# A change to a kernel

A Trainium2 kernel in raw Bass. Each change is traced through the code before it is run; then its result is given, and at the end why.

## The inputs

From the reference program:

~~~python
D_MODEL = 1024
BATCH = 1
SEQ = 512
DEPTH = 2
CONV_WIDTH = 3
HEAD_DIM = 64
N_HEADS = D_MODEL // HEAD_DIM
N_KV_GROUPS = 4
HEADS_PER_GROUP = N_HEADS // N_KV_GROUPS
N_BRANCH = 3
N_KV_SLOTS = 2 * N_BRANCH
CMP_BLOCK = 32
CMP_STRIDE = 16
CMP_HIDDEN = 256
SLC_BLOCK = 64
N_SELECT = 16
WINDOW = 512
Q_BLOCK = 128
FORCE_BONUS = 1000.0
ROPE_THETA = 10000.0
N_GROUPS = 4
EXPERTS_PER_GROUP = 8
N_EXPERTS = N_GROUPS * EXPERTS_PER_GROUP
TOP_K_INNER = 2
D_EXPERT = D_MODEL // 2
DISPATCH_ROWS = 256
RMS_EPS = 1e-6
kernel_name = 'hybrid_shortconv_nsa_hmoe'
_drawn_inputs = setup_inputs
def setup_inputs(seed: int = 0) -> dict:
    key = jax.random.key(seed)
    ks = iter(jax.random.split(key, 32))
    f32 = jnp.float32
    def nrm(shape, scale):
        return jax.random.normal(next(ks), shape, f32) * scale
    d = D_MODEL
    n_a = DEPTH // 2
    n_b = DEPTH - n_a
    gd = N_KV_GROUPS * HEAD_DIM
    qd = N_HEADS * HEAD_DIM
    cin = CMP_BLOCK * HEAD_DIM
    return {
        'x': nrm((BATCH, SEQ, d), 1.0),
        'positions': jnp.tile(jnp.arange(SEQ, dtype=jnp.int32)[None, :], (BATCH, 1)),
        'norm_mix': 1.0 + nrm((DEPTH, d), 0.02),
        'norm_ffn': 1.0 + nrm((DEPTH, d), 0.02),
        'conv_w_in': nrm((n_a, d, 3 * d), d ** -0.5),
        'conv_w': nrm((n_a, CONV_WIDTH, d), CONV_WIDTH ** -0.5),
        'conv_w_out': nrm((n_a, d, d), d ** -0.5),
        'norm_kv': 1.0 + nrm((d,), 0.02),
        'w_kv': nrm((d, N_KV_SLOTS * gd), d ** -0.5),
        'cmp_pos_k': nrm((CMP_BLOCK, HEAD_DIM), 0.1),
        'cmp_w1_k': nrm((cin, CMP_HIDDEN), cin ** -0.5),
        'cmp_w2_k': nrm((CMP_HIDDEN, HEAD_DIM), CMP_HIDDEN ** -0.5),
        'cmp_pos_v': nrm((CMP_BLOCK, HEAD_DIM), 0.1),
        'cmp_w1_v': nrm((cin, CMP_HIDDEN), cin ** -0.5),
        'cmp_w2_v': nrm((CMP_HIDDEN, HEAD_DIM), CMP_HIDDEN ** -0.5),
        'attn_w_in': nrm((n_b, d, qd + N_BRANCH * N_HEADS), d ** -0.5),
        'attn_w_out': nrm((n_b, qd, d), qd ** -0.5),
        'router_group_w': nrm((DEPTH, d, N_GROUPS), d ** -0.5),
        'router_group_b': nrm((DEPTH, N_GROUPS), 0.01),
        'router_expert_w': nrm((DEPTH, d, N_EXPERTS), d ** -0.5),
        'router_expert_b': nrm((DEPTH, N_EXPERTS), 0.01),
        'expert_w_gate': nrm((DEPTH, N_EXPERTS, d, D_EXPERT), d ** -0.5),
        'expert_w_up': nrm((DEPTH, N_EXPERTS, d, D_EXPERT), d ** -0.5),
        'expert_w_down': nrm((DEPTH, N_EXPERTS, D_EXPERT, d), D_EXPERT ** -0.5),
        'norm_final': 1.0 + nrm((d,), 0.02),
    }
def setup_inputs(seed=0):
    import zlib
    import numpy as np
    out = dict(_drawn_inputs(seed))
    spreads = {}
    factors = {'norm_kv': 6.137,
     'cmp_pos_k': 6.974,
     'router_group_b': 24.514,
     'norm_final': 8.478,
     'cmp_pos_v': 6.065}
    for name, (base, spread) in spreads.items():
        noise = np.random.default_rng([zlib.crc32(name.encode()), seed]).standard_normal(out[name].shape)
        drawn = base * np.exp(spread * noise) if base else spread * noise
        out[name] = __import__('jax').numpy.asarray(drawn.astype(out[name].dtype))
    for name, factor in factors.items():
        out[name] = (out[name] * factor).astype(out[name].dtype)
    return out
~~~

## The kernel

This version passes the check below. Parts that the changes do not touch are left out, as marked.

~~~python
import math
from contextlib import ExitStack
import concourse.bass as bass
from concourse import mybir
ALU = mybir.AluOpType
ACT = mybir.ActivationFunctionType
AX = mybir.AxisListType
F32 = mybir.dt.float32
F32R = mybir.dt.float32r
BF16 = mybir.dt.bfloat16
I32 = mybir.dt.int32
U32 = mybir.dt.uint32
P = 128
S = 512
D = 1024
NT = S // P
NK = D // P
EPS = 1e-6
NEG = -1e30
HD = 64
NH = 16
NG = 4
HPG = NH // NG
NBR = 3
CMP = 32
STRIDE = 16
NCMP = (S - CMP) // STRIDE + 1
NBLK = 32
HID = 256
NJ = CMP // 2
SCALE = HD ** -0.5
MAGIC = 12582912.0
# ... lines 33 to 35 left out
G = 4
EPG = 8
E = G * EPG
F = D // 2
KF = F // P
C = 64
N_OVF = 2 * S // C
# ... lines 43 to 46 left out
NR = 18
ORDER = ((0, 1, 2, 3, 4, 5, 6, 7, 12, 13, 14, 15, 8, 9, 10, 11, 16, 17),
# ... lines 49 to 52 left out
GS = PAIR * C
HK = NK // 2
NCH = E + N_OVF
NTK = 2 * NT
class Chain:
    def __init__(self, eng, sem, base=0):
        self.eng, self.sem, self.n, self.base = eng, sem, 0, base
    def step(self, ins):
        self.n += 1
        ins.then_inc(self.sem, 1)
        self.eng.wait_ge(self.sem, self.base + self.n)
class Mem:
    pass
def program(nc, a, out):
    with ExitStack() as ctx:
        m = Mem()
        m.a, m.out = a, out
        def sb(name, shape, dt=F32):
            return ctx.enter_context(nc.sbuf_tensor(name, shape, dt))
        def sem(name):
            return ctx.enter_context(nc.semaphore(name))
# ... lines 74 to 80 left out
        m.ident = sb("ident", [P, P])
        m.identb = sb("identb", [P, P], BF16)
        m.before = sb("before", [P, P], BF16)
        m.ones = sb("ones", [P, P], BF16)
        m.iota = sb("iota", [P, S])
# ... lines 86 to 89 left out
        m.part = sb("part", [P, 1])
# ... lines 91 to 93 left out
        m.banks = ctx.enter_context(nc.psum_tensor("ps", [P, 8, 512], F32))
        m.ps = [m.banks[:, i, :] for i in range(8)]
# ... lines 96 to 122 left out
def moe_memory(nc, m, L, ctx):
    m.load[L] = [m.sem(f"load{L}_{q}") for q in range(NR)]
    m.raw2 = ctx.enter_context(nc.sbuf_tensor(f"raw2_{L}", [P, NR0 - NPIECE, PIECE], F32))
    m.slot = ctx.enter_context(nc.sbuf_tensor(f"m{L}_slot", [P, NT, 2], F32))
def right(nc, ctx, *specs):
    return [ctx.enter_context(nc.sbuf_tensor(name, shape, dt, side="right")) for name, shape, dt in specs]
def overlay(nc, side, *specs):
    with ExitStack() as ctx:
        return [ctx.enter_context(nc.sbuf_tensor(name, shape, dt, side=side)) for name, shape, dt in specs]
# ... lines 132 to 137 left out
def setup(nc, m):
# ... lines 139 to 141 left out
    with nc.Block() as block:
# ... lines 143 to 147 left out
        def _(pool):
            pool.memset(m.ident[:], 0.0).then_inc(filled, 1)
            pool.memset(m.ones[:], 1.0).then_inc(filled, 1)
            pool.iota(m.iota[:], [[1, S]], base=0, channel_multiplier=0,
                      allow_small_or_imprecise_dtypes=True).then_inc(filled, 1)
            pool.iota(m.part[:], [[1, 1]], base=0, channel_multiplier=1,
                      allow_small_or_imprecise_dtypes=True).then_inc(filled, 1)
            pool.wait_ge(filled, 4)
            pool.affine_select(out=m.ident[:], in_=m.ident[:], compare_op=ALU.not_equal, fill=1.0, base=0,
                               pattern=[[-1, P]], channel_multiplier=1).then_inc(filled, 1)
            pool.affine_select(out=m.before[:], in_=m.ones[:], compare_op=ALU.is_gt, fill=0.0, base=0,
                               pattern=[[1, P]], channel_multiplier=-1).then_inc(filled, 1)
            pool.wait_ge(filled, 6)
            pool.tensor_copy(m.identb[:], m.ident[:]).then_inc(m.ready, 1)
            pool.wait_ge(m.ready, 1)
        @block.vector
        def _(dve):
            dve.wait_ge(filled, 4)
            for i in range(NTK):
                c = dve.tensor_scalar(m.token[:, i // 2, i % 2:i % 2 + 1], m.part[:], float(P * (i // 2) + 1), None, ALU.add)
            c.then_inc(m.coded, 1)
            dve.wait_ge(m.coded, 1)
class Norm:
    def __init__(self, m, name, n):
        self.m, self.n = m, n
        self.sq, self.ms, self.rt = m.sem(name + "_squares"), m.sem(name + "_mean"), m.sem(name + "_root")
        self.own, self.xn = m.sem(name + "_own"), m.sem(name + "_normed")
        self.tr = m.sem(name + "_transposed")
# ... lines 176 to 185 left out
    def vector_root(self, dve, t):
        m = self.m
        self.steps = self.steps or Chain(dve, self.own)
        own, ms, rs, tmp = self.steps, m.ss[:, 4 + t:5 + t], m.rstd[:, self.n, t:t + 1], m.ss[:, 8:9]
        dve.wait_ge(self.rt, t + 1)
        own.step(dve.reciprocal(rs, rs))
        own.step(dve.scalar_tensor_tensor(out=tmp, in0=rs, scalar=rs, in1=ms, op0=ALU.mult, op1=ALU.mult))
        own.step(dve.scalar_tensor_tensor(out=rs, in0=tmp, scalar=1.5, in1=rs, op0=ALU.add, op1=ALU.mult))
# ... lines 194 to 196 left out
    def tensor(self, pe, xn):
        for t in range(NT):
            pe.wait_ge(self.xn, t + 1)
            for k in range(NK):
                tr = pe.transpose(self.m.ps[k][:, t * P:(t + 1) * P], xn[:, t, k * P:(k + 1) * P], self.m.ident[:])
                if t == NT - 1:
                    tr.then_inc(self.tr, 1)
def conv_mixer(nc, m, r, hT, u, csb, y):
    a = m.a
    CW = 256
    NCH = D // CW
    with ExitStack() as ctx:
        def sb(name, shape, dt=F32):
            return ctx.enter_context(nc.sbuf_tensor(name, shape, dt))
# ... lines 211 to 220 left out
        s_ev = [m.sem("c_hT_act"), m.sem("c_hT_dve")]
# ... lines 222 to 241 left out
        def _(act):
            act.activation(m.rstd[:, 4, 0:1], m.part[:], ACT.Sqrt)
# ... lines 244 to 247 left out
            for k in range(0, NK, 2):
                act.wait_ge(nrm.tr, k + 1)
                act.activation(hT[:, k, :], m.ps[k][:], ACT.Copy, scale=gain[:, k:k + 1]).then_inc(s_ev[0], 1)
# ... lines 251 to 260 left out
        def _(dve):
# ... lines 262 to 271 left out
            for k in range(1, NK, 2):
                dve.wait_ge(nrm.tr, k + 1)
                dve.tensor_scalar(hT[:, k, :], m.ps[k][:], gain[:, k:k + 1], None, ALU.mult).then_inc(s_ev[1], 1)
# ... lines 275 to 290 left out
        def _(pe):
            nrm.tensor(pe, xn)
            for j in range(NK):
# ... lines 294 to 296 left out
                for i, c in enumerate((1, 2, 0)):
                    pe.wait_ge(s_win[n % 2][c], 16 * (n // 2 + 1))
                    for k in range(NK):
                        if j == 0 and i == 0:
                            pe.wait_ge(s_ev[k % 2], k // 2 + 1)
                        mm = pe.matmul(m.ps[3 * (j % 2) + i][:],
                                       win[:, n % 2, k, c, (j % 2) * P:(j % 2 + 1) * P], hT[:, k, :],
                                       start=(k == 0), stop=(k == NK - 1))
                    mm.then_inc(s_proj, 1)
            pe.wait_ge(s_wout, 16)
            pe.wait_ge(s_gated, NK)
            r.tensor(pe, gated, wout)
PIECES = (("expert_w_gate", 0), ("expert_w_up", 0), ("expert_w_gate", 1), ("expert_w_up", 1),
          ("expert_w_down", 0), ("expert_w_down", 1))
def ring(m, L, p):
    slot = ORDER[L][p % NR]
    if slot >= NR0:
        return m.raw3[:, slot - NR0, :]
    return m.raw[:, slot, :] if slot < NPIECE else m.raw2[:, slot - NPIECE, :]
def load_piece(sp, m, L, p, e):
    name, half = PIECES[p % NPIECE]
    rows = "e (h p k) n -> h e p (k n)" if name == "expert_w_down" else "e (p h k) n -> h e p (k n)"
    w = m.a[name][L].rearrange(rows, p=P, h=2)[half]
    w = w[e] if isinstance(e, int) else w[bass.ds(e, 1)].rearrange("e p n -> (e p) n")
    sp.dma_start(ring(m, L, p), w).then_inc(m.load[L][p % NR], 16)
def prefetch(sp, m, L, pieces):
    for p in pieces:
        load_piece(sp, m, L, p, p // NPIECE)
def by_k(x):
    return x.rearrange("p (q k) -> p k q", k=NK)
def by_k_out(x):
    return x.rearrange("p (k q) -> p k q", k=NK)
class Router:
    def __init__(self, nc, m, L, keep, tmp):
        self.nc, self.m, self.L = nc, m, L
        def sb(ctx, name, shape, dt=F32):
            side = "right" if ctx is keep else "left"
            return ctx.enter_context(nc.sbuf_tensor(f"r{L}_{name}", shape, dt, side=side))
        def sem(name):
            return m.sem(f"r{L}_{name}")
        self.wr, self.bias, self.lg = sb(tmp, "wr", [P, NK, NL]), sb(tmp, "bias", [P, NL]), sb(tmp, "lg", [P, NL])
        self.el, self.t32, self.falling = sb(tmp, "el", [P, E]), sb(tmp, "t32", [P, E]), sb(tmp, "falling", [P, E])
        self.oh, self.slot = sb(tmp, "oh", [P, 2, NT, E]), sb(tmp, "slot", [P, NT, E])
        self.late, self.gain = sb(tmp, "late", [P, NT, E]), sb(tmp, "gain", [P, NK])
        self.gp = sb(keep, "gp", [P, NK])
        self.inc = sb(keep, "inc", [P, E])
        self.gl, self.gexp = sb(keep, "gl", [P, NT, G]), sb(keep, "gexp", [P, NT, G])
        self.top = sb(keep, "top", [P, 2, NT])
        self.w = sb(keep, "w", [P, 4, NT])
        self.tabf = sb(keep, "tabf", [1, N_OVF + 1])
        self.rhot, self.chot, self.ctok, self.cwts = overlay(
            nc, "right", (f"r{L}_rhot", [P, NTK, C], F32R), (f"r{L}_chot", [P, NTK, NCH], F32),
            (f"r{L}_ctok", [P, NTK, NCH], F32R), (f"r{L}_cwts", [P, NTK, NCH], F32))
        self.coded = sb(keep, "coded", [P, NTK * (C + 3 * NCH)])
        self.idx, self.tok = sb(keep, "idx", [P, NCH // PAIR], U32), sb(keep, "tok", [P, NCH])
        self.rows = sb(keep, "rows", [P, 2, D])
        self.pos, self.col = sb(tmp, "pos", [P, 2, NTK]), sb(tmp, "col", [P, NCH])
        self.far = sb(tmp, "far", [P, NCH])
# ... lines 355 to 361 stand in the diff
        self.s_sq, self.s_ms, self.s_rt, self.s_xn = sem("squares"), sem("mean"), sem("root"), sem("normed")
        self.s_tr, self.s_ev = [sem("turned_low"), sem("turned_high")], [sem("hT_act"), sem("hT_dve")]
        self.s_wg = sem("weights_scaled")
        self.s_lg, self.s_one, self.s_rank, self.s_slots = sem("logits"), sem("onehot"), sem("ranks"), sem("slots_ready")
        self.s_ge, self.s_e = sem("exp_ready"), sem("exp_done")
        self.s_hot, self.s_tok, self.s_idx = sem("places_coded"), sem("tokens_found"), sem("indices")
        self.s_out, self.s_rows, self.s_zero = [sem("x_out_even"), sem("x_out_odd")], [sem("rows_even"), sem("rows_odd")], sem("rows_zeroed")
        self.s_cw, self.s_root = sem("weights_coded"), sem("rms_inverted")
        self.s_w, self.s_gb, self.s_own, self.s_own2 = sem("weights_in"), sem("gain_in"), sem("own"), sem("own_tail")
        self.s_table, self.s_places = sem("overflow_table"), sem("places_read")
        self.n = 1 + 2 * L
    def work(self, place):
        half = NK * S // 2
        self.xn = place[:, 0:half].rearrange("p (b d) -> p b d", b=2)
        self.hT = place[:, half:2 * half].rearrange("p (b k q) -> p b k q", b=2, k=NK)
    def sync_weights(self, sp):
        a, L = self.m.a, self.L
        with self.nc.allow_non_contiguous_dma(reason="router weights are 1% of the bytes"):
            sp.dma_start(self.wr[:, :, 0:G], a["router_group_w"][L].rearrange("(k p) g -> p k g", p=P)).then_inc(self.s_w, 16)
            sp.dma_start(self.wr[:, :, G:], a["router_expert_w"][L].rearrange("(k p) g -> p k g", p=P)).then_inc(self.s_w, 16)
            sp.dma_start(self.gp[:], a["norm_ffn"][L].rearrange("(p k) -> p k", k=NK)).then_inc(self.s_gb, 16)
            sp.dma_start(self.gain[:], a["norm_ffn"][L].rearrange("(k p) -> p k", p=P)).then_inc(self.s_w, 16)
            sp.dma_start(self.bias[:, 0:G], a["router_group_b"][L:L + 1, :].broadcast_to([P, G])).then_inc(self.s_w, 16)
            sp.dma_start(self.bias[:, G:], a["router_expert_b"][L:L + 1, :].broadcast_to([P, E])).then_inc(self.s_w, 16)
# ... lines 386 to 411 stand in the diff
                if t2 == t:
# ... lines 413 to 422 stand in the diff
                    if k == NK - 1:
                        mm.then_inc(self.s_o, 1)
                    if k == 1 and h == 0 and t:
                        turn(t - 1, 1)
                    if k == 1 and h == 1:
                        turn(t, 0)
                if h == 0 and t:
                    logits(t - 1, 1)
# ... lines 431 to 438 stand in the diff
                           start=(t == 0), stop=(t == NT - 1))
        mm.then_inc(self.s_rank, 1)
        pe.wait_ge(self.s_hot, 1)
        self.tensor_table(pe, m.ps[4], self.rhot[:], self.ctok[:], 1).then_inc(self.s_tok, 1)
    def tensor_table(self, pe, bank, rows, cols, halves):
        for i in range(NTK):
            for u in range(halves):
                mm = pe.matmul(bank[u * C:(u + 1) * C, 0:NCH], rows[:, i, :], cols[:, i, :],
                               start=(i == 0), stop=(i == NTK - 1))
        return mm
# ... lines 449 to 455 stand in the diff
            act.wait_ge(self.s_ms, t + 1)
            act.activation(m.rstd[:, self.n, t:t + 1], m.ss[:, 4 + t:5 + t], ACT.Sqrt, scale=-2.0).then_inc(self.s_rt, 1)
        def moved(t):
            act.wait_ge(self.s_tr[0], t + 1)
            if t >= 2:
                act.wait_ge(self.s_lg, t - 1)
            act.activation(self.hT[:, t % 2, 0:4, :].rearrange("p k q -> p (k q)"), m.ps[4][:], ACT.Copy
                           ).then_inc(self.s_ev[0], 1)
        def normed(t):
            act.wait_ge(self.s_root, t + 1)
            act.activation(by_k_out(self.xn[:, t % 2, :]), by_k(m.x[:, t, :]), ACT.Copy,
                           scale=m.rstd[:, self.n, t:t + 1]).then_inc(self.s_xn, 1)
        for t in range(NT):
            moved(t)
            squares(t)
            normed(t)
        act.wait_ge(self.s_ge, 1)
        act.activation(self.gexp[:], self.gl[:], ACT.Exp).then_inc(self.s_e, 1)
        act.activation(self.w[:, 1, :], self.w[:, 0, :], ACT.Exp).then_inc(self.s_e, 1)
    def first_rows(self, pool):
        pool.wait_ge(self.s_o, 1)
        pool.memset(self.rows[:], 0.0).then_inc(self.s_zero, 1)
        pool.wait_ge(self.s_zero, 1)
    def gather(self, pool, q):
        pool.indirect_dma_start(out=self.rows[:, q % 2, :], out_offset=None, in_=self.m.rows_x[self.L][:, :],
                                in_offset=bass.IndirectOffsetOnAxis(ap=self.idx[:, q:q + 1], axis=0),
                                bounds_check=S - 1, oob_is_err=False).then_inc(self.s_rows[q % 2], 16)
# ... lines 483 to 492 stand in the diff
            dve.tensor_scalar(ms, m.ss[:, t:t + 1], -0.5 / D, -0.5 * EPS, ALU.mult, ALU.add).then_inc(self.s_ms, 1)
            dve.wait_ge(self.s_rt, t + 1)
            own.step(dve.reciprocal(rs, rs))
# ... lines 496 to 506 stand in the diff
                                              op0=ALU.is_equal, op1=ALU.mult))
            own.step(dve.tensor_reduce(self.c1[:, 0:1], scratch, AX.X, ALU.max))
        def choose(t):
            dve.wait_ge(self.s_lg, t + 1)
            own.step(dve.scalar_tensor_tensor(out=self.lg[:], in0=m.ps[6][:, t * NL:(t + 1) * NL],
                                              scalar=m.rstd[:, self.n, t:t + 1], in1=self.bias[:],
                                              op0=ALU.mult, op1=ALU.add))
            gl, neg = self.lg[:, 0:G], self.t4[:, 1, :]
            first_max(gl, G, self.c1[:, 1:2], self.t4[:, 0, :])
            own.step(dve.tensor_scalar(neg, self.t4[:, 0, :], self.c1[:, 0:1], NEG, ALU.not_equal, ALU.mult))
# ... lines 517 to 523 stand in the diff
                if k == 0:
# ... lines 525 to 536 stand in the diff
                              ).then_inc(self.s_wg, 1)
            dve.wait_ge(self.s_wg, 1)
        def slots():
            rank = m.ps[7][:, 0:NT * E].rearrange("p (t e) -> p t e", t=NT)
            cnt = m.ps[7][:, NT * E:(NT + 1) * E]
            ovn, begin = self.ovn[:], self.begin[:]
            def each(x):
# ... lines 544 to 559 stand in the diff
            own.step(c)
            dve.tensor_reduce(m.slot[:].rearrange("p t k -> p k t"), self.oh[:], AX.X, ALU.add).then_inc(self.s_slots, 1)
            dve.wait_ge(self.s_slots, 1)
        def table():
            slot = m.slot[:].rearrange("p t k -> p (t k)")
            col, row = self.pos[:, 0], self.pos[:, 1]
            own.step(dve.tensor_scalar(col, slot, 0.5 - C / 2, MAGIC * C, ALU.add, ALU.add))
            own.step(dve.tensor_scalar(col, col, MAGIC * C, None, ALU.subtract))
            own.step(dve.tensor_tensor(row, slot, col, ALU.subtract))
            dve.tensor_tensor(self.chot[:], self.col[:].unsqueeze(1).broadcast_to([P, NTK, NCH]),
                              col.unsqueeze(2).broadcast_to([P, NTK, NCH]), ALU.is_equal).then_inc(self.s_own, 1)
            own.n += 1
            own.step(dve.tensor_tensor(self.rhot[:], m.iota[:, 0:C].unsqueeze(1).broadcast_to([P, NTK, C]),
                                       row.unsqueeze(2).broadcast_to([P, NTK, C]), ALU.is_equal))
            dve.tensor_tensor(self.ctok[:], self.chot[:], m.token[:].rearrange("p t k -> p (t k)").unsqueeze(2)
                              .broadcast_to([P, NTK, NCH]), ALU.mult).then_inc(self.s_hot, 1)
            found = m.ps[4][0:C, 0:NCH]
            far = self.far[0:C, :]
            dve.wait_ge(self.s_tok, 1)
            own.step(dve.tensor_scalar(far, found, 0.5, FAR, ALU.is_lt, ALU.mult))
            for u in range(PAIR):
                dve.scalar_tensor_tensor(out=self.idx[u * C:(u + 1) * C, :], in0=found[:, u::PAIR], scalar=-1.0,
                                         in1=far[:, u::PAIR], op0=ALU.add, op1=ALU.add).then_inc(self.s_idx, 1)
        constants()
        for t in range(NT):
            add(t, 0)
            if t:
# ... lines 587 to 595 stand in the diff
        choose(NT - 1)
        slots()
        table()
    def vector_tail(self, dve):
        m, w = self.m, self.w
        own = Chain(dve, self.s_own2)
        dve.wait_ge(self.s_e, 2)
        own.step(dve.tensor_reduce(w[:, 2, :], self.gexp[:], AX.X, ALU.add))
        own.step(dve.tensor_scalar(w[:, 3, :], w[:, 1, :], 1.0, None, ALU.add))
        own.step(dve.tensor_tensor(w[:, 2, :], w[:, 2, :], w[:, 3, :], ALU.mult))
        own.step(dve.reciprocal(m.wts[:, :, 0], w[:, 2, :]))
# ... lines 607 to 612 stand in the diff
        own.step(dve.tensor_reduce(self.tabf[:, 1:], self.tab, AX.X, ALU.add))
        own.step(dve.tensor_scalar(self.tabf[:], self.tabf[:], float(E - 1), None, ALU.min))
        own.step(dve.tensor_copy(m.ovf_e[:], self.tabf[:]))
        dve.tensor_copy(m.novf[:], self.inc[0:1, E - 1:E]).then_inc(self.s_table, 1)
        for u in range(2):
            own.step(dve.tensor_scalar(self.tok[u * C:(u + 1) * C, :], m.ps[4][0:C, 0:NCH], 1.0, None, ALU.subtract))
        dve.nop().then_inc(self.s_places, 1)
def may_wait(eng, s, v):
    if not isinstance(v, int) or v > 0:
        eng.wait_ge(s, v)
def experts(nc, m, L, r):
    with ExitStack() as ctx:
        def sb(name, shape, dt=F32):
            return ctx.enter_context(nc.sbuf_tensor(f"e{L}_{name}", shape, dt))
        def sem(name):
            return m.sem(f"e{L}_{name}")
        m.raw3 = sb("raw3", [P, NR - NR0, PIECE])
        rows = r.rows
        xT = sb("xT", [P, 2, NK, GS])
        r.tab = xT[0:1, 0, :, :].rearrange("p k s -> p (k s)")[:, 0:N_OVF * E].rearrange("p (j e) -> p j e", e=E)
        sg_hid = sb("sg_hid", [P, F])
        hid, sg = sg_hid[0:C, :], sg_hid[C:P, :]
        hT = sb("hT", [P, KF, C])
        yhi, ylo = sb("yhi", [P, NY, 512], F32R), sb("ylo", [P, NY, 512], F32R)
        pick = sb("pick", [P, PAIR, S], F32R)
        wtab = sb("wtab", [P, NCH])
        gb = r.coded[:, 0:D]
        s_xt, s_xev = sem("x_transposed"), sem("x_evicted")
        s_used = sem("weights_used")
        s_sg, s_hid = sem("silu"), sem("hidden")
        s_ht, s_hev = sem("h_transposed"), sem("h_evicted")
        s_wt, s_wtab = sem("weight_table"), sem("weight_table_copied")
        s_yhi, s_ylo, s_pick = sem("y_high"), sem("y_low"), sem("picked")
        s_comb, s_add = sem("combined"), sem("added")
        s_last, s_sum = sem("last_combined"), sem("last_added")
        s_gb, s_y, s_out = sem("gain_in"), sem("scaled"), sem("out")
        s_olo, s_end_hi, s_end_lo = sem("overflow_low"), sem("end_high"), sem("end_low")
        ps_gu, ps_h, ps_y, ps_t = m.ps[0], m.ps[3], m.ps[4], m.ps[6]
        ps_c = ((m.ps[1], m.ps[2]), (m.ps[5], m.ps[7]))
        load = m.load[L]
        wait = may_wait
        nrm = Norm(m, f"e{L}_next", 4 if L else 2)
        next_xn = m.qr[:].rearrange("p k s -> p (k s)").rearrange("p (t d) -> p t d", t=NT)
        LAST = 4 * (E // PAIR - 1)
        def y_place(c):
            return min(c, E - 1) % NY
        def pick_place(c):
            return min(c, E - 1) % PAIR
        def pending(c):
            return (E - 2, E - 1) if c == E else (c - 1,)
        def picked(c):
            return E + 3 + 2 * (c - E)
        def turn_bank(n):
            return m.ps[7] if n == 1 else ps_t
        def pe_turn(pe, n):
            q, h = n // 2, n % 2
            pe.wait_ge(r.s_rows[q % 2], 16 * (q // 2 + 1))
            wait(pe, s_xev, n if n != 1 else 0)
            for k in range(HK):
                tr = pe.transpose(turn_bank(n)[:, k * GS:(k + 1) * GS], rows[:, q % 2, (h * HK + k) * P:(h * HK + k + 1) * P],
                                  m.ident[:])
            tr.then_inc(s_xt, 1)
        def pe_gate_up(pe, c):
            q, u = c // PAIR, c % PAIR
            wait(pe, s_hid, c)
            for b in range(2):
# ... lines 679 to 682 left out
                for kk in range(4):
                    k = 4 * b + kk
                    for i, p in enumerate(pieces):
                        mm = pe.matmul(ps_gu[C - C * i:2 * C - C * i, :], xT[:, q % 2, k, u * C:(u + 1) * C],
                                       ring(m, L, p)[:, kk * F:(kk + 1) * F], start=(k == 0), stop=(k == NK - 1))
                        if kk == 3:
                            mm.then_inc(s_used, 1)
        def pe_transpose(pe, c):
            wait(pe, s_hid, c + 1)
            wait(pe, s_hev, c)
            for i in range(KF):
                h, kk = i // 2, i % 2
                tr = pe.transpose(ps_h[:, i * C:(i + 1) * C], hid[:, h * (F // 2) + kk:(h + 1) * (F // 2):2],
                                  m.ident[0:C, 0:C])
            tr.then_inc(s_ht, 1)
        def pe_down(pe, c):
# ... lines 699 to 703 left out
            for h in range(2):
                p = NPIECE * c + 4 + h
                wait(pe, load[p % NR], p // NR * 16 + 16)
                for kk in range(2):
                    for n in range(2):
                        mm = pe.matmul(ps_y[n * C:(n + 1) * C, :], hT[:, 2 * h + kk, :],
                                       ring(m, L, p)[:, kk * D + n * 512:kk * D + (n + 1) * 512],
                                       start=(h == 0 and kk == 0), stop=(h == 1 and kk == 1))
                mm.then_inc(s_used, 1)
        def pe_products(pe, c, parts, t, banks, first, done=None):
            for part in parts:
                for n in range(2):
                    half, last = slice(n * C, (n + 1) * C), part is ylo and done is not None
                    mm = pe.matmul(banks[n][:], pick[half, pick_place(c), t * P:(t + 1) * P],
                                   part[half, y_place(c), :], start=(first and part is yhi), stop=last)
                    if last:
                        mm.then_inc(done, 1)
# ... lines 721 to 757 left out
        def act_step(act, c):
            wait(act, s_used, c * NPIECE + 4)
            wait(act, s_hid, c)
            act.activation(sg, ps_gu[C:2 * C, :], ACT.Silu).then_inc(s_sg, 1)
# ... lines 762 to 776 left out
        def dve_pick(dve, c):
            if PAIR <= c < E:
                dve.wait_ge(s_comb, 8 * (c // PAIR))
            dve.tensor_scalar(pick[:, pick_place(c), :], m.iota[:], r.tok[:, c:c + 1], None, ALU.is_equal
                              ).then_inc(s_pick, 1)
        def dve_end_place(dve, c):
            dve.wait_ge(s_comb, 2 * LAST + 8 * (c - E + 1))
            dve_pick(dve, c)
            if c == E:
                dve.tensor_scalar(pick[:, pick_place(E - 2), :], m.iota[:], -1.0, None, ALU.is_equal).then_inc(s_pick, 1)
# ... lines 787 to 798 left out
        def dve_low(dve, c, done):
            w = min(c, E - 1)
            dve.scalar_tensor_tensor(out=ylo[:, y_place(c), :], in0=ps_y[:], scalar=wtab[:, w:w + 1],
                                     in1=yhi[:, y_place(c), :].bitcast(F32), op0=ALU.mult, op1=ALU.subtract
                                     ).then_inc(done, 1)
        def dve_sum(dve, t, n, bank, done):
            x = m.x[:, t, n * 512:(n + 1) * 512]
            return dve.tensor_tensor(x, x, bank[:], ALU.add).then_inc(done, 1)
# ... lines 807 to 810 left out
        def dve_step(dve, c):
# ... lines 812 to 816 left out
            dve.tensor_tensor(hid, sg, ps_gu[0:C, :], ALU.mult).then_inc(s_hid, 1)
# ... lines 818 to 828 left out
            dve.tensor_copy(hT[:].rearrange("p k c -> p (k c)"), ps_h[:, 0:KF * C]).then_inc(s_hev, 1)
# ... lines 830 to 853 left out
            def step(c):
                e = c
                if c >= E:
                    e = sp.value_load(m.ovf_e[0:1, c - E + 1:c - E + 2], min_val=0, max_val=E - 1)
                for p in range(NPIECE * c, NPIECE * (c + 1)):
                    if p >= NR:
                        sp.wait_ge(s_used, p - NR + 1)
                        load_piece(sp, m, L, p, e)
# ... lines 862 to 890 left out
        def _(act):
# ... lines 892 to 895 left out
            act.activation(m.rstd[:, 5, 0:1], m.part[:], ACT.Sqrt)
# ... lines 897 to 977 left out
def shared_kv(nc, m, ctx):
    a = m.a
    NF = 4 + 4 + 8
    NB = NG * NCMP
    def keep(name, shape, dt=F32):
        return ctx.enter_context(nc.sbuf_tensor("a_" + name, shape, dt))
# ... lines 984 to 986 left out
    with ExitStack() as tmp:
        def sb(name, shape, dt=F32):
            return tmp.enter_context(nc.sbuf_tensor("b_" + name, shape, dt))
# ... lines 990 to 1006 left out
        hT = cv_flat[:, 2 * S:2 * S + 4 * NB].rearrange("p (i k n) -> p i k n", i=2, k=2)
        pc = two_flat[:, 0:2 * S].rearrange("p (b n c) -> p b n c", b=2, c=NBLK)
        pcT = two_flat[:, 2 * S:4 * S].rearrange("p (b q) -> p b q", b=2)
        FB, VB, SB, PB = (7, 0, 1), (3, 6), (3, 5), (2, 4)
        BANK_G, BANK_T = 4, 6
        HB = (5, 6)
# ... lines 1013 to 1020 left out
        s_tr, s_hT, s_out, s_kc = m.sem("z_tr"), m.sem("z_hT"), m.sem("z_out"), m.sem("z_kc")
        s_csc, s_cmx, s_cex, s_cpn = (m.sem("t_cmp_" + n) for n in ("scores", "shifted", "exp", "scaled"))
        s_ctr, s_cT, s_cpv, s_co = (m.sem("t_cmp_" + n) for n in ("tr", "pT", "pv", "out"))
# ... lines 1024 to 1028 left out
        block = tmp.enter_context(nc.Block())
# ... lines 1030 to 1054 left out
        def _(pool):
# ... lines 1056 to 1060 left out
            pool.affine_select(out=m.causal[:], in_=m.causal[:], compare_op=ALU.is_ge, fill=-NEG, base=0,
                               pattern=[[-1, P]], channel_multiplier=1).then_inc(s_mask, 1)
            for t in range(NT):
                pool.affine_select(out=cmask[:, t, :], in_=cmask[:, t, :], compare_op=ALU.is_ge, fill=NEG,
                                   base=t * P - (CMP - 1), pattern=[[-STRIDE, NBLK]],
                                   channel_multiplier=1).then_inc(s_mask, 1)
        @block.scalar
        def _(act):
# ... lines 1069 to 1075 left out
            def rotated(i):
                j, bank = i - 4, m.ps[FB[i % 3]]
# ... lines 1078 to 1080 left out
                act.activation(rotated_source(i), bank[:], ACT.Copy).then_inc(s_raw, 1)
                if j >= 2:
                    act.wait_ge(s_rot, j - 1)
                for o in range(4):
                    sw = act.activation(prod[32 * o:32 * o + 32, j % 2, 1, :], bank[32 * (o ^ 1):32 * (o ^ 1) + 32, :],
# ... lines 1086 to 1138 left out
        def _(dve):
# ... lines 1140 to 1145 left out
            def angles():
# ... lines 1147 to 1150 left out
                own.step(dve.tensor_scalar(a1, a0, 1.0 / (2 * PI), MAGIC, ALU.mult, ALU.add))
                own.step(dve.tensor_scalar(a1, a1, MAGIC, None, ALU.subtract))
# ... lines 1153 to 1227 left out
            def hidden_turned(i):
                dve.wait_ge(s_tr, i + 1)
                dve.tensor_copy(hT[:, i], m.ps[HB[i]][:, 0:2 * NB].rearrange("p (k n) -> p k n", k=2)).then_inc(s_hT, 1)
# ... lines 1231 to 1243 left out
            def cmp_shift(g):
# ... lines 1245 to 1259 left out
                dve.tensor_tensor(p, p, per_head(mxs), ALU.subtract).then_inc(s_cmx, 1)
# ... lines 1261 to 1310 left out
        def _(pe):
            def feature(i):
# ... lines 1313 to 1322 left out
                for k in range(NK):
# ... lines 1324 to 1327 left out
                    mm = pe.matmul(m.ps[FB[i % 3]][:], wk[:, n % 2, k, (i % 2) * P:(i % 2 + 1) * P], h[:, k, :],
                                   start=(k == 0), stop=(k == NK - 1))
                mm.then_inc(s_feat, 1)
            def gate_products():
                pe.wait_ge(s_wg, 16)
                for t in range(NT):
                    for k in range(NK):
                        mm = pe.matmul(m.ps[BANK_G][:, t * NH * NBR:(t + 1) * NH * NBR], hq[:, k, t * P:(t + 1) * P],
                                       wg[:, k, :], start=(k == 0), stop=(k == NK - 1))
                mm.then_inc(s_gate, 1)
            def hidden(i):
                pe.wait_ge(s_w1[i], 16)
                pe.wait_ge(s_blk, i + 1)
                for j in range(NJ):
                    mm = pe.matmul(m.ps[HB[i]][0:NB, 0:HID], blk[:, i, j].rearrange("p g c -> p (g c)"), w1[i][:, j, :],
                                   start=(j == 0), stop=(j == NJ - 1))
                mm.then_inc(s_hid, 1)
            def hidden_turn(i):
                pe.wait_ge(s_gelu, i + 1)
                for k in range(2):
                    tr = pe.transpose(m.ps[HB[i]][:, k * NB:(k + 1) * NB], hid[0:NB, i, k * P:(k + 1) * P],
                                      m.ident[0:NB, 0:NB])
                tr.then_inc(s_tr, 1)
            def keys():
                pe.wait_ge(s_z, 64)
                pe.wait_ge(s_hT, 1)
                for k in range(2):
                    mm = pe.matmul(m.ps[SB[0]][0:64, 0:NB], w2[:, 0, k, :], hT[:, 0, k, :], start=(k == 0), stop=(k == 1))
                mm.then_inc(s_out, 1)
            def values_compressed():
                pe.wait_ge(s_hT, 2)
                for g in range(NG):
                    for k in range(2):
                        mm = pe.matmul(m.ps[PB[0]][0:NCMP, g * HD:(g + 1) * HD], hT[:, 1, k, g * NCMP:(g + 1) * NCMP],
                                       w2[:, 1, k, :], start=(k == 0), stop=(k == 1))
                mm.then_inc(s_out, 1)
            def cmp_scores(g):
# ... lines 1365 to 1369 left out
                for t in range(NT):
                    for h in range(HPG):
                        rows = slice(64 * (h % 2), 64 * (h % 2) + 64)
                        c = (2 * t + h // 2) * NBLK
                        mm = pe.matmul(m.ps[SB[h % 2]][:, c:c + NBLK], m.q[rows, 2 * g + h // 2, t * P:(t + 1) * P],
                                       kc[rows, g, :], start=True, stop=True)
                        if t == NT - 1 and h >= 2:
                            mm.then_inc(s_csc, 1)
            def cmp_turn(g):
# ... lines 1379 to 1383 left out
                for t in range(NT):
                    tr = pe.transpose(m.ps[BANK_T][:, t * P:(t + 1) * P],
                                      pc[:, g % 2, t * HPG:(t + 1) * HPG, :].rearrange("p h c -> p (h c)"), m.ident[:])
                tr.then_inc(s_ctr, 1)
            def cmp_product(g):
# ... lines 1389 to 1395 left out
                for pair in range(2):
                    mm = pe.matmul(m.ps[PB[pair]][:], vc[:, g, pair, :], pcT[:, g % 2, :], start=True, stop=True)
                mm.then_inc(s_cpv, 1)
            def token_major(t):
# ... lines 1400 to 1405 left out
                for k in range(NK):
                    mm = pe.matmul(m.ps[VB[t % 2]][:].rearrange("p (b c) -> p b c", b=2), hkv[:, k, t * P:(t + 1) * P],
                                   wv[:, :, k, :], start=(k == 0), stop=(k == NK - 1))
                mm.then_inc(s_tok, 1)
# ... lines 1410 to 1443 left out
def attention(nc, m, r):
    a = m.a
    with ExitStack() as ctx:
        def sb(name, shape, dt=F32):
            return ctx.enter_context(nc.sbuf_tensor("t_" + name, shape, dt))
        oT = m.q
        wout = m.raw[:, 2:6, :].rearrange("p q (j n) -> p (q j) n", n=D)
        NB = 4
# ... lines 1452 to 1456 left out
        TB, OB = (4, 5), (6, 7)
        s_wo = m.sem("t_wout_in")
        s_sc, s_mn, s_ex, s_factor = m.sem("t_scores"), m.sem("t_min"), m.sem("t_exp"), m.sem("t_factor")
        s_scaled, s_tr, s_pv, s_oT = m.sem("t_scaled"), m.sem("t_tr"), m.sem("t_pv"), m.sem("t_oT")
# ... lines 1461 to 1463 left out
        before = [sum(t + 1 for t, g, b in steps[:i]) for i in range(len(steps) + 1)]
# ... lines 1465 to 1470 left out
        def bank(n):
# ... lines 1472 to 1485 left out
        def _(pe):
            def scores(i, pair):
# ... lines 1488 to 1491 left out
                for h in (2 * pair, 2 * pair + 1):
                    rows = slice(64 * (h % 2), 64 * (h % 2) + 64)
                    mm = pe.matmul(m.ps[h][:, 0:n], m.qr[rows, (g * HPG + h) // 2, t * P:(t + 1) * P],
                                   m.kT[rows, b, g, 0:n], start=True, stop=t >= MASK_T)
                    if t >= MASK_T:
                        mm.then_inc(s_sc, 1)
# ... lines 1498 to 1501 left out
            def values(i, half):
                for j in half_of(i, half):
# ... lines 1504 to 1506 left out
                    for h in range(HPG):
# ... lines 1508 to 1510 left out
                        tr = pe.transpose(bank(n)[:, c:c + P], pr[:, i % NB, h, j * P:(j + 1) * P], m.ident[:])
                    tr.then_inc(s_tr, 1)
            def product(i, half):
# ... lines 1514 to 1517 left out
                for j in half_of(i, half):
                    wait_moved(pe, before[i] + j)
                    for odd in range(2):
                        mm = pe.matmul(m.ps[OB[o % 2]][HD * odd:HD * odd + HD, 0:2 * P],
                                       m.v[:, j, b, g, :], prT[:, i % NB, j, odd * 2 * P:(odd + 1) * 2 * P],
                                       start=(b == 0 and j == 0), stop=(b == N_SHARED - 1 and j == t))
                    if j == t:
                        mm.then_inc(s_pv, 1)
# ... lines 1526 to 1536 left out
        def move(eng, name, copy, i, half):
            if i >= NB and half == 0:
                eng.wait_ge(s_pv, i - NB + 1)
            for j in half_of(i, half):
                n = before[i] + j
                if mover[n] == name:
                    eng.wait_ge(s_tr, n + 1)
                    copy(prT[:, i % NB, j, :], bank(n)[:]).then_inc(s_prT[name], 1)
# ... lines 1545 to 1587 left out
        def _(act):
            def exps(i, pair):
                if i >= NB and pair == 0:
                    act.wait_ge(s_tr, before[i - NB + 1])
# ... lines 1592 to 1621 left out
~~~

## The check

Each version is built for the chip and then run in the instruction-level simulator with its race detector on. The run must end, and the outputs must be finite and agree with the reference within bounds. A version can fail by a data race, a semaphore race, a deadlock, NaN or inf, wrong values, a read of memory that it has not written, or a refusal by the build. The simulator fills memory that was never written with NaN and refuses most reads of bytes that still belong to an earlier tile.

## Change 1, to the kernel above

~~~diff
--- before.py
+++ after.py
@@ -355,7 +355,7 @@
         self.both = sb(tmp, "both", [P, NT, E], BF16)
         self.t4 = sb(tmp, "t4", [P, 2, G])
         self.c1 = sb(tmp, "c1", [P, 4])
-        self.one, self.base = sb(tmp, "one", [P, E]), sb(tmp, "base", [P, 2, E])
+        self.one, self.base = sb(tmp, "one", [P, E]), sb(tmp, "base", [P, E])
         self.ovn, self.begin = sb(tmp, "ovn", [P, E]), sb(tmp, "begin", [P, E])
         self.nsum = sb(tmp, "nsum", [P, 1])
         self.s_o, self.s_res = sem("out"), sem("res")
@@ -386,26 +386,29 @@
     def sync_ring(self, sp):
         for t in range(NT):
             if t == NT - 1:
-                sp.wait_ge(self.s_o, 2 * NT)
+                sp.wait_ge(self.s_o, 2 * NT + 1)
                 prefetch(sp, self.m, self.L, range(8, 12))
             sp.wait_ge(self.s_xn, t + 1)
             sp.dma_start(self.m.rows_x[self.L][t * P:(t + 1) * P, :], self.xn[:, t % 2, :]).then_inc(self.s_out[t % 2], 16)
     def tensor(self, pe, feats, w):
         m = self.m
-        def turn(t, h):
-            pe.wait_ge(self.s_res, 2 * t + h + 1)
-            pe.wait_ge(self.s_ev[h], t)
-            for k in range(4 * h, 4 * h + 4):
-                tr = pe.transpose(m.ps[4 + h][:, k % 4 * P:(k % 4 + 1) * P], m.x[:, t, k * P:(k + 1) * P], m.ident[:])
+        def turn(t, h, part=None):
+            first, n = (4 * h, 4) if part is None else (4 * h + 2 * part, 2)
+            pe.wait_ge(self.s_res, 2 * t + h + 1 + (part or 0))
+            if not part:
+                pe.wait_ge(self.s_ev[h], t)
+            for k in range(first, first + n):
+                tr = pe.transpose(m.ps[0 if part else 4 + h][:, k % 4 * P:(k % 4 + 1) * P], m.x[:, t, k * P:(k + 1) * P], m.ident[:])
             tr.then_inc(self.s_tr[h], 1)
-        def logits(t, h):
+        def logits(t, h, part=None):
             if t == 0:
                 pe.wait_ge(self.s_wg, 1)
-            pe.wait_ge(self.s_ev[h], t + 1)
-            for k in range(4 * h, 4 * h + 4):
+            first, n = (4 * h, 4) if part is None else (4 * h + 2 * part, 2)
+            pe.wait_ge(self.s_ev[h], t + 1 + (part or 0))
+            for k in range(first, first + n):
                 mm = pe.matmul(m.ps[6][:, t * NL:(t + 1) * NL], self.hT[:, t % 2, k, :], self.wr[:, k, :],
                                start=(k == 0), stop=(k == NK - 1))
-            if h:
+            if h and part != 0:
                 mm.then_inc(self.s_lg, 1)
         def rank(t):
             for t2 in range(t + 1):
@@ -413,10 +416,26 @@
                     pe.wait_ge(self.s_one, t + 1)
                 pe.matmul(m.ps[7][:, t * E:(t + 1) * E], (m.before if t2 == t else m.ones)[:],
                           self.both[:, t2, :], start=(t2 == 0), stop=(t2 == t))
+        def quarters(t):
+            for part in range(2):
+                c = 512 + 256 * part
+                if part:
+                    pe.wait_ge(self.s_res, 2 * t)
+                for k in range(NK):
+                    mm = pe.matmul(m.ps[(3, 1)[part]][:, 0:256], feats[:, k, t * P:(t + 1) * P],
+                                   w[:, k, c:c + 256], start=(k == 0), stop=(k == NK - 1))
+                    if part == 0 and k == 3:
+                        turn(t, 0)
+                    if part == 1 and k == 3:
+                        turn(t, 1, 0)
+                mm.then_inc(self.s_o, 1)
         for t in range(NT):
             for h in range(2):
                 if t >= 2:
                     pe.wait_ge(self.s_res, 2 * (t - 2) + h + 1)
+                if t == NT - 1 and h == 1:
+                    quarters(t)
+                    continue
                 for k in range(NK):
                     mm = pe.matmul(m.ps[2 * (t % 2) + h][:], feats[:, k, t * P:(t + 1) * P],
                                    w[:, k, h * 512:(h + 1) * 512], start=(k == 0), stop=(k == NK - 1))
@@ -431,8 +450,9 @@
             if t:
                 rank(t - 1)
             logits(t, 0)
-        turn(NT - 1, 1)
-        logits(NT - 1, 1)
+        logits(NT - 1, 1, 0)
+        turn(NT - 1, 1, 1)
+        logits(NT - 1, 1, 1)
         rank(NT - 1)
         for t in range(NT):
             mm = pe.matmul(m.ps[7][:, NT * E:(NT + 1) * E], m.ones[:], self.both[:, t, :],
@@ -449,7 +469,7 @@
     def scalar(self, act):
         m = self.m
         def squares(t):
-            act.wait_ge(self.s_res, 2 * t + 2)
+            act.wait_ge(self.s_res, 2 * t + 2 + (t == NT - 1))
             if t >= 2:
                 act.wait_ge(self.s_out[t % 2], 16 * (t // 2))
             act.activation(self.xn[:, t % 2, :], m.x[:, t, :], ACT.Square, accum_out=m.ss[:, t:t + 1]).then_inc(self.s_sq, 1)
@@ -483,10 +503,12 @@
     def vector(self, dve):
         m = self.m
         own = Chain(dve, self.s_own)
-        def add(t, h):
-            dve.wait_ge(self.s_o, 2 * t + h + 1)
-            x = m.x[:, t, h * 512:(h + 1) * 512]
-            dve.tensor_tensor(x, x, m.ps[2 * (t % 2) + h][:], ALU.add).then_inc(self.s_res, 1)
+        def add(t, h, part=None):
+            first, n = (0, 512) if part is None else (256 * part, 256)
+            dve.wait_ge(self.s_o, 2 * t + h + 1 + (part or 0))
+            x = m.x[:, t, h * 512 + first:h * 512 + first + n]
+            bank = 2 * (t % 2) + h if not part else 1
+            dve.tensor_tensor(x, x, m.ps[bank][:, 0:n], ALU.add).then_inc(self.s_res, 1)
         def root(t):
             ms, rs, tmp = m.ss[:, 4 + t:5 + t], m.rstd[:, self.n, t:t + 1], self.nsum[:]
             dve.wait_ge(self.s_sq, t + 1)
@@ -496,11 +518,13 @@
             own.step(dve.scalar_tensor_tensor(out=tmp, in0=rs, scalar=rs, in1=ms, op0=ALU.mult, op1=ALU.mult))
             dve.scalar_tensor_tensor(out=rs, in0=tmp, scalar=1.5, in1=rs, op0=ALU.add, op1=ALU.mult).then_inc(self.s_root, 1)
             dve.wait_ge(self.s_root, t + 1)
-        def moved(t):
-            dve.wait_ge(self.s_tr[1], t + 1)
+        def moved(t, part=None):
+            first, n = (0, 4) if part is None else (2 * part, 2)
+            dve.wait_ge(self.s_tr[1], t + 1 + (part or 0))
             if t >= 2:
                 dve.wait_ge(self.s_lg, t - 1)
-            dve.tensor_copy(self.hT[:, t % 2, 4:8, :].rearrange("p k q -> p (k q)"), m.ps[5][:]).then_inc(self.s_ev[1], 1)
+            dve.tensor_copy(self.hT[:, t % 2, 4 + first:4 + first + n, :].rearrange("p k q -> p (k q)"),
+                            m.ps[0 if part else 5][:, first * P:(first + n) * P]).then_inc(self.s_ev[1], 1)
         def first_max(vals, n, top, scratch):
             own.step(dve.tensor_reduce(top, vals, AX.X, ALU.max))
             own.step(dve.scalar_tensor_tensor(out=scratch, in0=vals, scalar=top, in1=self.falling[:, 0:n],
@@ -517,7 +541,6 @@
             own.step(dve.tensor_tensor(self.el[:].rearrange("p (g e) -> p g e", g=G),
                                        self.lg[:, G:].rearrange("p (g e) -> p g e", g=G),
                                        neg.unsqueeze(2).broadcast_to([P, G, EPG]), ALU.add))
-            own.step(dve.tensor_scalar(self.gl[:, t, :], gl, self.c1[:, 1:2], None, ALU.subtract))
             for k in range(2):
                 first_max(self.el[:], E, self.top[:, k, t:t + 1], self.t32[:])
                 own.step(dve.tensor_scalar(self.oh[:, k, t, :], self.t32[:], self.c1[:, 0:1], None, ALU.is_equal))
@@ -525,12 +548,12 @@
                     own.step(dve.scalar_tensor_tensor(out=self.el[:], in0=self.oh[:, 0, t, :], scalar=NEG, in1=self.el[:],
                                                       op0=ALU.mult, op1=ALU.add))
             dve.tensor_tensor(self.both[:, t, :], self.oh[:, 0, t, :], self.oh[:, 1, t, :], ALU.add).then_inc(self.s_one, 1)
+            own.step(dve.tensor_scalar(self.gl[:, t, :], gl, self.c1[:, 1:2], None, ALU.subtract))
         def constants():
             own.step(dve.tensor_scalar(self.falling[:], m.iota[:, 0:E], -1.0, 64.0, ALU.mult, ALU.add))
-            own.step(dve.memset(self.one[:], 1.0))
+            own.step(dve.memset(self.one[:], -float(C)))
             own.step(dve.tensor_scalar(self.col[:], m.iota[:, 0:NCH], float(C), None, ALU.mult))
-            own.step(dve.tensor_scalar(self.base[:, 0, :], m.iota[:, 0:E], float(C), None, ALU.mult))
-            own.step(dve.tensor_scalar(self.base[:, 1, :], m.iota[:, 0:E], -float(C), float(C * E - C), ALU.mult, ALU.add))
+            own.step(dve.tensor_scalar(self.base[:], m.iota[:, 0:E], float(C), None, ALU.mult))
         def scaled_weights():
             dve.wait_ge(self.s_w, 80)
             dve.tensor_tensor(self.wr[:], self.wr[:], self.gain[:].unsqueeze(2).broadcast_to([P, NK, NL]), ALU.mult
@@ -544,16 +567,13 @@
                 return x.unsqueeze(1).broadcast_to([P, NT, E])
             dve.tensor_tensor(self.w[:, 0, :], self.top[:, 1, :], self.top[:, 0, :], ALU.subtract).then_inc(self.s_ge, 1)
             dve.wait_ge(self.s_rank, 1)
-            own.step(dve.tensor_scalar(ovn, cnt, -(C / 2 + 0.5), 1.0 / C, ALU.add, ALU.mult))
-            own.step(dve.tensor_scalar(ovn, ovn, MAGIC, None, ALU.add))
-            own.step(dve.tensor_scalar(ovn, ovn, MAGIC, 0.0, ALU.subtract, ALU.max))
-            own.step(dve.tensor_tensor_scan(self.inc[:], self.one[:], ovn, 0.0, ALU.mult, ALU.add))
+            own.step(dve.tensor_scalar(ovn, cnt, -(C / 2 + 0.5), MAGIC * C, ALU.add, ALU.add))
+            own.step(dve.tensor_scalar(ovn, ovn, MAGIC * C, 0.0, ALU.subtract, ALU.max))
+            own.step(dve.tensor_tensor_scan(self.inc[:], self.one[:], ovn, float(C * E), ALU.add, ALU.add))
             own.step(dve.tensor_tensor(begin, self.inc[:], ovn, ALU.subtract))
-            own.step(dve.scalar_tensor_tensor(out=begin, in0=begin, scalar=float(C), in1=self.base[:, 1, :],
-                                              op0=ALU.mult, op1=ALU.add))
             own.step(dve.scalar_tensor_tensor(out=self.late[:], in0=rank, scalar=float(C) - 0.5, in1=each(begin),
                                               op0=ALU.is_gt, op1=ALU.mult))
-            own.step(dve.tensor_tensor(self.slot[:], rank, each(self.base[:, 0, :]), ALU.add))
+            own.step(dve.tensor_tensor(self.slot[:], rank, each(self.base[:]), ALU.add))
             own.step(dve.tensor_tensor(self.slot[:], self.slot[:], self.late[:], ALU.add))
             for k in range(2):
                 c = dve.tensor_tensor(self.oh[:, k], self.slot[:], self.oh[:, k], ALU.mult)
@@ -587,9 +607,12 @@
                 choose(t - 1)
             else:
                 scaled_weights()
-            add(t, 1)
-            if t == NT - 1:
-                moved(t)
+            if t < NT - 1:
+                add(t, 1)
+            else:
+                for part in range(2):
+                    add(t, 1, part)
+                    moved(t, part)
             root(t)
             if t < NT - 1:
                 moved(t)
@@ -607,6 +630,8 @@
         own.step(dve.tensor_tensor(m.wts[:, :, 1], m.wts[:, :, 0], w[:, 1, :], ALU.mult))
         dve.tensor_tensor(self.cwts[:], self.chot[:], m.wts[:].rearrange("p t k -> p (t k)").unsqueeze(2)
                           .broadcast_to([P, NTK, NCH]), ALU.mult).then_inc(self.s_cw, 1)
+        own.step(dve.tensor_scalar(self.inc[:], self.inc[:], 1.0 / C, float(1 - E), ALU.mult, ALU.add))
+        own.step(dve.tensor_tensor(self.inc[:], self.inc[:], m.iota[:, 0:E], ALU.add))
         own.step(dve.tensor_tensor(self.tab, self.inc[0:1, :].unsqueeze(1).broadcast_to([1, N_OVF, E]),
                                    m.iota[0:1, 0:N_OVF].unsqueeze(2).broadcast_to([1, N_OVF, E]), ALU.is_le))
         own.step(dve.memset(self.tabf[:, 0:1], float(E - 1)))
~~~

### Trace

1. Hunks in the diff's order.
 - `base` shrinks from [P,2,E] to [P,E].
 - `sync_ring`: its `s_o` wait becomes 2*NT+1 = 9.
 - `turn`/`logits`: gain `part`; banks 4, 5 and now 0; `s_tr`, `s_ev`, `s_res`, `s_lg`.
 - `quarters(t)`: new; banks 3 and 1, 256 columns each, `s_o`; replaces t=3, h=1.
 - PE tail: `logits(3,1,0)`, `turn(3,1,1)`, `logits(3,1,1)`.
 - `squares`: waits one higher at t=3.
 - `add`/`moved`: gain `part`; `s_res`, `s_ev[1]`, banks 3, 1, 5, 0.
 - `choose`: the `gl` subtraction moves to the end.
 - `constants`: `one` = -64, one `base` row.
 - `slots`: overflow arithmetic scaled by C.
 - Vector main loop: two parts at t=3.
 - `vector_tail`: two steps on `inc`.

2. Counting `s_o`. Each of t=0,1,2 gives two, so 6; t=3, h=0 gives 7; `quarters` does `mm.then_inc(self.s_o, 1)` after each part, giving 8 and 9. `add(3,1,0)` waits 2*3+1+1 = 8 and `add(3,1,1)` waits 9. The SP wait of 9 precedes loading pieces 8 to 11, so it still follows the last product that reads `w`. These values agree.

3. Counting `s_res`. `add(3,0)` makes 7, the parts make 8 and 9. `turn(3,0)` waits 7; `turn(3,1,0)` waits 8 and reads x columns 512:768, exactly those `add(3,1,0)` wrote; `turn(3,1,1)` waits 9 and reads 768:1024. `squares(3)` waits 6+2+1 = 9, so it sees the whole row. Each increment comes from the vector engine alone, in its order.

4. Counting `s_tr[1]` and `s_ev[1]`. Tiles 0 to 2 leave both at 3. `turn(3,1,0)` makes `s_tr[1]` 4 and `turn(3,1,1)` 5; `moved(3,0)` waits 4, `moved(3,1)` waits 5. Their increments bring `s_ev[1]` to 4 and 5, which `logits(3,1,0)` and `logits(3,1,1)` wait for. `s_lg` rises only when `h and part != 0`, so part 0 adds none and tile 3 gives exactly one: 4, which `choose(3)` waits for.

5. Is any PSUM bank reused too early? Bank 3 was last read by `add(1,1)`; the loop's `s_res` wait for t=3, h=1 is 2*1+1+1 = 4, which is that add. Bank 1 was last read by `add(2,1)`, increment 6; `if part: pe.wait_ge(self.s_res, 2 * t)` waits 6. Bank 5 was last copied by `moved(2)`; `turn(3,1,0)` waits `s_ev[1]` >= 3. Bank 0 was last read by `add(2,0)`, increment 5; `turn(3,1,1)` waits 9. Its missing `s_ev` wait is therefore harmless.

6. Can two engines meet in one bank now? While `add(3,1,0)` reads bank 3, PE fills bank 1 and then bank 5. While `moved(3,0)` reads bank 5, PE is in banks 1, 7 and 6. `add(3,1,1)` reads bank 1 after `s_o` = 9, the last product there. `moved(3,1)` reads bank 0 while PE is held at `s_ev[1]` >= 5. Bank 6: `logits(3,0)` follows `rank(2)`, which waits `s_one` >= 3, and that increment comes after `choose(2)` has read bank 6. The Trainium skill's PSUM page demands separation by bank and quadrant; these waits give it.

7. Are accumulation groups cut by the inserted work? The skill's PSUM page says a first matmul clears bits across its whole bank in the quadrants it writes. In `quarters`, `turn` at k=3 writes bank 4 or 5 while the open group is in bank 3 or 1. The tile 3 logits group in bank 6 starts at k=0 and is interrupted only by a transpose into bank 0. The tile 2 group there closed in `logits(2,1)`, during t=3, h=0. No open group loses its bits.

8. Does the order of waits close a cycle? PE at t=3: `turn(2,1)` needs `s_res` 6, and `logits(2,1)` needs `s_ev[1]` 3 from `moved(2)`, which comes after `root(2)`; ACT squares tile 2 at `s_res` 6. Then part 0 reaches k=3 and needs `add(3,0)`, whose `s_o` 7 is already posted. Vector does `choose(2)` (`s_lg` 3, posted), then `add(3,1,0)` at `s_o` 8. Part 1 reaches k=3, needs 8, posts `s_tr[1]` 4; `moved(3,0)` goes. Part 1 ends at `s_o` 9, `add(3,1,1)` posts 9. PE passes `logits(3,0)` (`s_ev[0]` 4 from ACT, whose transposes came in part 0), `logits(3,1,0)`, and `turn(3,1,1)`; `moved(3,1)` frees `logits(3,1,1)`. `root(3)` comes after both moves and needs only ACT's squares at 9. The chain runs forward throughout.

9. Indices. `quarters` uses weight columns 512:768 and 768:1024, output 256 columns. Part 1 transposes k=6,7 to columns `k % 4 * P` = 256 and 384 of bank 0; `moved` reads `first * P` = 256 to 512 there and writes hT rows 6:8. Part 0 uses columns 0:256 and rows 4:6. `hT` buffer 1 was last read by `logits(1,1)`; the `s_lg` >= 2 wait in both parts covers it.

10. Does the moved `gl` step read changed bytes? It reads `lg[:, 0:G]` and `c1[:, 1:2]`. The later `first_max` calls write `c1[:, 0:1]`, `top` and `t32`; the NEG update writes `el`. Both inputs survive. `own.step` waits for the result before `slots` posts `s_ge`, so ACT's Exp sees all four tiles. The preceding `both` instruction shares no written bytes with it.

11. Rounding. MAGIC*C = 1.5*2^29, where fp32 spacing is 64. With cnt 64, 31.5 rounds to 0; with 65, 32.5 rounds to 64; with 0, -32.5 rounds to -64 and `max` makes 0. So `ovn` is 64 times the former count. `cnt - 32.5` is exact and halves never tie.

12. Scan. With state + (-64) + ovn from 2048, inc[e] = 2048 - 64(e+1) + 64*cum(e). Then `begin` = 1984 - 64e + 64*cum(e-1), identical to the removed product with `base[:, 1, :]`. All are small exact integers. The scan has the same SBUF operands and now two adds.

13. Does any consumer still expect the old `inc`? In the tail, inc/64 + (1-32) = cum - e, and adding `m.iota[:, 0:E]` gives cum. Both steps are chained and precede `tab` and the `novf` copy. `one` and `base` have no other printed reader. Uses in left-out lines cannot be checked, though the Router's body is nearly all visible.

14. Forecast. The riskiest new access is the transpose of part 1 into bank 0 with no eviction wait of its own; `pe.wait_ge(self.s_res, 2 * t + h + 1 + (part or 0))` at 9 orders it behind `add(2,0)`. Counts, banks and arithmetic all agree, so the version should pass; what remains is a reader in unprinted lines.

Verdict before the run: it passes the check (chance of passing: 92 in 100).

### Result

The version passed the check. It also gave the right result on a Trainium2 chip.

## Why change 1 passed

A near version failed with a data race:

~~~text
PsumBankConflict: PSUM bank conflict (core 0): DVE READ(ps) and the earlier PE WRITE(ps) both use PSUM bank 3, partitions 0-31, and nothing orders them: the earlier instruction is PE instruction #347 and engine DVE is only synchronized with PE instructions through #343.
Prior Instruction I-1064 :  PE Matmult out=[dt.float32@ps_set+1792:[[4096, 128], [1, 256]]] in=[dt.float32@raw2_0_set+16128:[[20480, 128], [1, 256]], dt.float32@c_gated_set+1920:[[4096, 128], [1, 128]]] start_tensor_calc=False stop_tensor_calc=False tile_size=(128, 128) tile_position=(0, 0) 
[cut]
~~~

From that version to this one:

~~~diff
--- before.py
+++ after.py
@@ -399,5 +399,5 @@
                 pe.wait_ge(self.s_ev[h], t)
             for k in range(first, first + n):
-                tr = pe.transpose(m.ps[4 + h][:, k % 4 * P:(k % 4 + 1) * P], m.x[:, t, k * P:(k + 1) * P], m.ident[:])
+                tr = pe.transpose(m.ps[0 if part else 4 + h][:, k % 4 * P:(k % 4 + 1) * P], m.x[:, t, k * P:(k + 1) * P], m.ident[:])
             tr.then_inc(self.s_tr[h], 1)
         def logits(t, h, part=None):
@@ -420,6 +420,8 @@
             for part in range(2):
                 c = 512 + 256 * part
+                if part:
+                    pe.wait_ge(self.s_res, 2 * t)
                 for k in range(NK):
-                    mm = pe.matmul(m.ps[2 * (t % 2) + 1][:, 256 * part:256 * part + 256], feats[:, k, t * P:(t + 1) * P],
+                    mm = pe.matmul(m.ps[(3, 1)[part]][:, 0:256], feats[:, k, t * P:(t + 1) * P],
                                    w[:, k, c:c + 256], start=(k == 0), stop=(k == NK - 1))
                     if part == 0 and k == 3:
@@ -506,5 +508,6 @@
             dve.wait_ge(self.s_o, 2 * t + h + 1 + (part or 0))
             x = m.x[:, t, h * 512 + first:h * 512 + first + n]
-            dve.tensor_tensor(x, x, m.ps[2 * (t % 2) + h][:, first:first + n], ALU.add).then_inc(self.s_res, 1)
+            bank = 2 * (t % 2) + h if not part else 1
+            dve.tensor_tensor(x, x, m.ps[bank][:, 0:n], ALU.add).then_inc(self.s_res, 1)
         def root(t):
             ms, rs, tmp = m.ss[:, 4 + t:5 + t], m.rstd[:, self.n, t:t + 1], self.nsum[:]
@@ -522,5 +525,5 @@
                 dve.wait_ge(self.s_lg, t - 1)
             dve.tensor_copy(self.hT[:, t % 2, 4 + first:4 + first + n, :].rearrange("p k q -> p (k q)"),
-                            m.ps[5][:, first * P:(first + n) * P]).then_inc(self.s_ev[1], 1)
+                            m.ps[0 if part else 5][:, first * P:(first + n) * P]).then_inc(self.s_ev[1], 1)
         def first_max(vals, n, top, scratch):
             own.step(dve.tensor_reduce(top, vals, AX.X, ALU.max))
~~~

The change could most easily have broken where the last half tile is split: the vector engine adds the first 256 columns while TensorE is still producing the second 256. The skill's PSUM page decides the case: two engines may not use one bank in the same quadrant at once, even on disjoint columns.

Here part 0 goes to bank 3 and part 1 to bank 1 through `m.ps[(3, 1)[part]][:, 0:256]`, and `add` picks its source by `bank = 2 * (t % 2) + h if not part else 1`. Bank 1's former content is guarded by `pe.wait_ge(self.s_res, 2 * t)`: at t=3 the value 6 is the completion of `add(2, 1)`, the last reader there. `add(3, 1, 1)` waits for `s_o` 9, after the last product.

The near version put both parts in bank 3. Its message gives a PE write at offset 1792 = 3*512 + 256, the second half of bank 3, with `c_gated_set+1920` = 3*512 + 384, so k=3 at t=3. The reader, not named by the message, is likely `add(3, 1, 0)`. Its `s_o` wait of 8 covers PE only through #343, likely the last product of part 0; #347 is then the fourth of part 1. Disjoint columns did not help. The new version also ran right on the chip; the near version on a chip is not run.

The trace in hindsight. The forecast was right. Steps 5 and 6 decided it: bank 3 is read while PE works in bank 1, and `s_res` 6 frees bank 1 from `add(2,1)`.

Step 6 is false in "PE fills bank 1 and then bank 5" while `add(3,1,0)` reads bank 3. `turn(3,1,0)` waits for `s_res` 8, which that add posts when it completes, so PE reaches only bank 1 during the read.

Step 13 left open a reader of `inc`, `one` or `base` in unprinted lines; the pass shows that none spoils the result. The arithmetic of steps 11 to 13 recounts correctly.

To carry over. When one matmul output is split so that one half is evacuated while the other is still being computed, check that the halves lie in different PSUM banks (or at least different quadrants), not merely in different columns, and that the borrowed bank's last reader is waited for.
